# A change to a kernel

A Trainium2 kernel in Tile. Each change is traced through the code before it is run; then its result is given, and at the end why.

## The inputs

From the reference program:

~~~python
D_MODEL = 1024
BATCH = 1
SEQ = 256
DEPTH = 2
CHUNK = 64
N_A_LAYERS = max(1, DEPTH // 2)
N_B_LAYERS = DEPTH - N_A_LAYERS
GLA_HEADS = 4
GLA_DK = D_MODEL // 2 // GLA_HEADS
GLA_DV = D_MODEL // GLA_HEADS
GLA_GATE_RANK = 16
GLA_GATE_TAU = 16.0
GLA_HK = GLA_HEADS * GLA_DK
GLA_HV = GLA_HEADS * GLA_DV
GLA_IN = 2 * GLA_HK + 2 * GLA_HV + GLA_GATE_RANK
DIFF_HEADS = 8
DIFF_DH = D_MODEL // (2 * DIFF_HEADS)
DIFF_DV = 2 * DIFF_DH
DIFF_QK = DIFF_HEADS * DIFF_DH
Q_BLOCK = 128
REL_BUCKETS = 32
REL_MAX_DIST = 128
MOE_GROUPS = 4
MOE_EXPERTS_PER_GROUP = 4
MOE_EXPERTS = MOE_GROUPS * MOE_EXPERTS_PER_GROUP
MOE_TOPK = 2
MOE_FF = D_MODEL // 2
DEEPNORM_ALPHA = (2.0 * DEPTH) ** 0.25
DEEPNORM_BETA = (8.0 * DEPTH) ** -0.25
LN_EPS = 1e-5
NEG_INF = -1e30
kernel_name = 'hybrid_gla_diffattn_hmoe_yoco'
_drawn_inputs = setup_inputs
def setup_inputs(seed: int = 0) -> dict:
    key = jax.random.key(seed)
    ks = jax.random.split(key, 24)
    def nrm(k, shape, scale):
        return jax.random.normal(k, shape, jnp.float32) * scale
    D = D_MODEL
    return {
        'x': nrm(ks[0], (BATCH, SEQ, D), 1.0),
        'a_w_in': nrm(ks[1], (N_A_LAYERS, D, GLA_IN), D ** -0.5),
        'a_w_gate2': nrm(ks[2], (N_A_LAYERS, GLA_GATE_RANK, GLA_HK), GLA_GATE_RANK ** -0.5),
        'a_b_gate': nrm(ks[3], (N_A_LAYERS, GLA_HK), 0.1),
        'a_g_norm': 1.0 + nrm(ks[4], (N_A_LAYERS, GLA_HV), 0.02),
        'a_w_out': nrm(ks[5], (N_A_LAYERS, GLA_HV, D), GLA_HV ** -0.5 * DEEPNORM_BETA),
        'kv_w': nrm(ks[6], (D, 2 * DIFF_QK + DIFF_HEADS * DIFF_DV), D ** -0.5),
        'b_w_q': nrm(ks[7], (N_B_LAYERS, D, 2 * DIFF_QK), D ** -0.5),
        'b_lam_q1': nrm(ks[8], (N_B_LAYERS, DIFF_DH), 0.1),
        'b_lam_k1': nrm(ks[9], (N_B_LAYERS, DIFF_DH), 0.1),
        'b_lam_q2': nrm(ks[10], (N_B_LAYERS, DIFF_DH), 0.1),
        'b_lam_k2': nrm(ks[11], (N_B_LAYERS, DIFF_DH), 0.1),
        'b_g_sub': 1.0 + nrm(ks[12], (N_B_LAYERS, DIFF_DV), 0.02),
        'b_w_out': nrm(ks[13], (N_B_LAYERS, DIFF_HEADS * DIFF_DV, D), (DIFF_HEADS * DIFF_DV) ** -0.5 * DEEPNORM_BETA),
        'rel_table': nrm(ks[14], (REL_BUCKETS, DIFF_HEADS), 0.2),
        'moe_w_group': nrm(ks[15], (DEPTH, D, MOE_GROUPS), D ** -0.5),
        'moe_b_group': nrm(ks[16], (DEPTH, MOE_GROUPS), 0.01),
        'moe_w_router': nrm(ks[17], (DEPTH, D, MOE_EXPERTS), D ** -0.5),
        'moe_b_router': nrm(ks[18], (DEPTH, MOE_GROUPS, MOE_EXPERTS_PER_GROUP), 0.01),
        'moe_w_gate': nrm(ks[19], (DEPTH, MOE_EXPERTS, D, MOE_FF), D ** -0.5),
        'moe_w_up': nrm(ks[20], (DEPTH, MOE_EXPERTS, D, MOE_FF), D ** -0.5),
        'moe_w_down': nrm(ks[21], (DEPTH, MOE_EXPERTS, MOE_FF, D), MOE_FF ** -0.5 * DEEPNORM_BETA),
        'ln_g': 1.0 + nrm(ks[22], (DEPTH, 2, D), 0.02),
        'ln_b': nrm(ks[23], (DEPTH, 2, D), 0.02),
    }
def setup_inputs(seed=0):
    import zlib
    import numpy as np
    out = dict(_drawn_inputs(seed))
    spreads = {}
    factors = {'a_b_gate': 4.601,
     'a_g_norm': 7.799,
     'b_lam_k1': 8.0,
     'b_lam_q2': 8.0,
     'b_g_sub': 8.0,
     'moe_b_group': 7.457,
     'moe_b_router': 7.872}
    for name, (base, spread) in spreads.items():
        noise = np.random.default_rng([zlib.crc32(name.encode()), seed]).standard_normal(out[name].shape)
        drawn = base * np.exp(spread * noise) if base else spread * noise
        out[name] = jnp.asarray(drawn.astype(out[name].dtype))
    for name, factor in factors.items():
        out[name] = (out[name] * factor).astype(out[name].dtype)
    return out
~~~

## The kernel

This version passes the check below. Parts that the changes do not touch are left out, as marked.

~~~python
import contextlib
import math
import numpy as np
import concourse.bass as bass
import concourse.tile as tile
from concourse import mybir
from concourse._compat import with_exitstack
F32 = mybir.dt.float32
F32R = mybir.dt.float32r
I32 = mybir.dt.int32
AF = mybir.ActivationFunctionType
ALU = mybir.AluOpType
AX = mybir.AxisListType
PSUM = bass.MemoryType.PSUM
DRAM = bass.MemoryType.DRAM
D = 1024
S = 256
KC = D // 128
E = 16
FF = 512
ALPHA = math.sqrt(2.0)
EPS = 1e-5
LAM0 = 0.8 - 0.6 * math.exp(-0.3)
RING = 16
OFF = 1000.0
EARLY = 3
C_AN, C_M1, C_IND, C_IO, C_S4, C_ONE, C_SUM, C_EPS, C_ID, C_U = 0, 128, 256, 258, 322, 342, 343, 344, 345, 473
NCB = 345
P_G, P_B, P_GN, P_GS, P_WR = 0, 32, 64, 72, 73
NPB = 73 + 512
R_BR, R_LAM, R_BG = 0, 40, 296
@with_exitstack
def body(ctx, tc, x, w_in, wa_out, kv_w, wq, wb_out, wg, wu, wd, gate2, rows, rtab, lng, lnb, cblob, pblob, onehot, out):
    nc = tc.nc
    pe, act, dve, pool, sp = nc.tensor, nc.scalar, nc.vector, nc.gpsimd, nc.sync
    const = ctx.enter_context(tc.tile_pool(name="const", bufs=1))
    ringp = ctx.enter_context(tc.tile_pool(name="ring", bufs=RING))
    spare = ctx.enter_context(tc.tile_pool(name="spare", bufs=1))
    small = ctx.enter_context(tc.tile_pool(name="small", bufs=1))
    psum = ctx.enter_context(tc.tile_pool(name="psum", bufs=1, space=PSUM))
    dram = ctx.enter_context(tc.tile_pool(name="dram", bufs=1, space=DRAM))
    uid = [0]
    def nm(s):
        uid[0] += 1
        return f"{s}{uid[0]}"
    def pA():
        return psum.tile([128, 512], F32, tag="A", bufs=4, name=nm("pA"))
    def pB():
        return psum.tile([128, 512], F32, tag="B", bufs=2, name=nm("pB"))
    def pC():
        return psum.tile([128, 512], F32, tag="C", bufs=2, name=nm("pC"))
    def sm(shape, tag, dt=F32, bufs=2):
        return small.tile(shape, dt, tag=tag, bufs=bufs, name=nm(tag))
    act.preload_act_table_set("natural_log_exp_and_others")
    cb = const.tile([128, NCB], F32, name="cb")
    xa = const.tile([128, 2, D], F32, name="xa")
    for b in range(2):
        sp.dma_start(xa[:, b], x[0, b * 128:(b + 1) * 128])
    ident_r = const.tile([128, 128], F32R, name="ident_r")
    ident = ident_r.bitcast(F32)
    zero_r = const.tile([128, 1], F32R, name="zero_r")
    iota = cb[:, C_IO:C_IO + 64]
    pb = const.tile([128, NPB], F32, name="pb")
    rw = const.tile([1, R_LAM], F32, name="rw")
    lnr = const.tile([64, 256], F32R, name="lnr")
    sel_r = const.tile([64, 32], F32R, name="sel_r")
    ones_r = const.tile([128, 128], F32R, name="ones")
    ones = ones_r.bitcast(F32)
    cmp_ = const.tile([128, 10, 4, 4], F32, name="cmp")
    pool.memset(cmp_, 0.0)
    def newton(y, v, t):
        dve.tensor_mul(t, y, y)
        dve.scalar_tensor_tensor(t, t, -0.5, v, op0=ALU.mult, op1=ALU.mult)
        dve.scalar_tensor_tensor(y, t, 1.5, y, op0=ALU.add, op1=ALU.mult)
    def newton_rsqrt(v, shape, tag):
        y = sm(shape, tag + "y")
        t = sm(shape, tag + "t")
        dve.tensor_scalar(y.bitcast(I32), v.bitcast(I32), 1, None, op0=ALU.arith_shift_right)
        dve.tensor_scalar(y.bitcast(I32), y.bitcast(I32), -1, 0x5F3759DF, op0=ALU.mult, op1=ALU.add)
        for _ in range(3):
            newton(y, v, t)
        return y
    last_hi = [None]
    def split_w(pool_, t, k, scale=None):
        src = t[k // 4][:, k % 4]
        hi = pool_.tile([128, 512], F32R, tag="hi", bufs=3, name=nm("hi"))
        last_hi[0] = hi
        lo = pool_.tile([128, 512], F32R, tag="lo", bufs=2, name=nm("lo"))
        if scale is None:
            act.activation(hi, src, AF.Copy)
            dve.tensor_sub(lo, src, hi)
        else:
            act.activation(hi, src, AF.Copy, scale=scale)
            dve.scalar_tensor_tensor(lo, src, scale, hi, op0=ALU.mult, op1=ALU.subtract)
        return hi, lo
    def mm3(o, l, r, first, last, skip=False):
        pe.matmul(o, l[0], r[0], start=first, stop=False, skip_group_check=skip)
        pe.matmul(o, l[0], r[1], start=False, stop=False, skip_group_check=skip)
        pe.matmul(o, l[1], r[0], start=False, stop=last, skip_group_check=skip)
    def proj_tok(pool_, t, xs, evac=None, scale=None):
        ps = [pA(), pA()]
        ws = []
        def block(b, k):
            tk = slice(b * 128, b * 128 + 128)
            mm3(ps[b], [a[:, tk] for a in xs(k)], ws[k], k == 0, k == KC - 1)
# ... lines 106 to 117 left out
    def proj_T(pool_, t, x_, evac, side=iter(())):
        ps = [pA(), pA()]
        for k in range(KC):
            hi, lo = split_w(pool_, t, k)
            if k in (2, 5):
                next(side, None)
            for c in range(4):
                w = slice(c * 128, c * 128 + 128)
                o = ps[c // 2][:, (c % 2) * 256:(c % 2) * 256 + 256]
                mm3(o, (hi[:, w], lo[:, w]), (x_[0][:, k], x_[1][:, k]), k == 0 and c % 2 == 0, k == KC - 1, True)
        for j in range(2):
            evac(j, ps[j])
    def transposes(src, evac, kps=range(4), filler=0):
        for kp in kps:
            p = pC()
            for b in range(2):
                for kk in range(2):
                    k = 2 * kp + kk
                    mm = pe.transpose(p[:, kk * 256 + b * 128:kk * 256 + b * 128 + 128], src[:, b, k * 128:(k + 1) * 128], ident)
                if filler and kp == b == 0:
                    fill(filler, mm)
            evac(kp, p)
    def zero(p, start=True):
        return pe.matmul(p, zero_r.broadcast_to([128, 128]), zero_r.broadcast_to([128, 512]), start=start, stop=False, skip_group_check=True)
    def fill(n, after):
        p = pB()
        with tc.issue_after(getattr(after, "ins", after)):
            for i in range(n):
                zero(p)
    def split_T(hl):
        def ev(kp, p):
            pv = p.rearrange("p (k t) -> p k t", k=2)
            hi, lo = hl(kp)
            act.activation(hi, pv, AF.Copy)
            dve.tensor_sub(lo, pv, hi)
        return ev
    def bcast_row(r, tile_):
        p = tile_()
        for q in range(2):
            pe.matmul(p[:, q * 256:q * 256 + 256], sel_r[:, 2 * r + q:2 * r + q + 1].broadcast_to([64, 128]), lnr, start=True, stop=True)
        return p
    def add_branch(st, ps, b, h):
        v = xa[:, b, h * 512:(h + 1) * 512]
        dve.scalar_tensor_tensor(v, v, 1.0, ps, op0=ALU.mult, op1=ALU.add, accum_out=st[0][:, b, h:h + 1])
        act.activation(ps, v, AF.Square, accum_out=st[1][:, b, h:h + 1])
    def norm_stats():
        return sm([128, 2, 2], "lns"), sm([128, 2, 2], "lnq")
    def norm_mean(st):
        nd = sm([128, 2], "lnm")
        for b in range(2):
            dve.tensor_scalar(nd[:, b:b + 1], st[0][:, b, 0:1], st[0][:, b, 1:2], -1.0 / D, op0=ALU.add, op1=ALU.mult)
        return nd
    def norm_rstd(st, nd):
        a = sm([128, 2], "lna")
        dve.tensor_mul(a, nd, nd)
        dve.tensor_scalar(a, a, -EPS, None, op0=ALU.add)
        v = sm([128, 2], "lnv")
        for b in range(2):
            dve.tensor_scalar(v[:, b:b + 1], st[1][:, b, 0:1], st[1][:, b, 1:2], 1.0 / D, op0=ALU.add, op1=ALU.mult)
        dve.tensor_sub(v, v, a)
        y = sm([128, 2], "lny")
        act.activation(y, v, AF.Abs_reciprocal_sqrt)
        newton(y, v, a)
        return y
    def rsqrt_var(y, var):
        v, t = sm([128, 1], "lnv"), sm([128, 1], "lna")
        act.activation(y, var, AF.Abs_reciprocal_sqrt, bias=cb[:, C_EPS:C_EPS + 1])
        pool.tensor_scalar(v, var, EPS, None, op0=ALU.add)
        pool.tensor_scalar(t, y, v, y, op0=ALU.mult, op1=ALU.mult)
        pool.tensor_scalar(t, t, -0.5, 1.5, op0=ALU.mult, op1=ALU.add)
        pool.tensor_mul(y, y, t)
    def ring_slot():
        return ringp.tile([128, 2048], F32, tag="ring", name=nm("W"))
# ... lines 191 to 227 left out
    def spare_tile(i, shape, dt, name):
        return spare.tile(shape, dt, tag=f"x{i}", bufs=1, name=name)
    M0, M1 = [], []
    mix0 = tc.tile_pool(name="mix0", bufs=1)
    mp = mix0.__enter__()
    scr = spare_tile(2, [128, 2048], F32, "scr")
    jk = scr[:, 1280:1536]
# ... lines 235 to 244 left out
    def gate_loads():
        sp.dma_start(cb, cblob[:, 0:NCB])
        sp.dma_start(u_f, cblob[:, C_U:C_U + 128])
        sp.dma_start(lrw[:, :, 0:16], w_in[0, :, 3072:3088].rearrange("(k p) f -> p k f", p=128))
        for c in range(4):
            sp.dma_start(g2[32 * c:32 * c + 16], gate2[0])
        sp.dma_start(g2[16:17], rows[0:1, R_BG:R_BG + 512])
    head_cols = lambda h: [(w_in[0], h * 128, 128), (w_in[0], 512 + h * 128, 128), (w_in[0], 1024 + h * 256, 256)]
    u_r = const.tile([128, 128], F32R, name="u_r")
    W_h = [load_cols(head_cols(0), gate_loads)]
    tab = mp.tile([64, 1024], F32, tag="o", name="tab")
# ... lines 256 to 271 left out
    tvd = dram.tile([8, 384], F32, name="tvd")
# ... lines 273 to 286 left out
    def last_loads():
        late["m"].send([spare_tile(j, [128, 2048], F32, nm("W")) for j in (2, 0, 1)])
        next(late["m"])
    wrg, rowb = [], []
    def constants():
# ... lines 292 to 295 left out
        for layer in range(2):
            i = 2 * layer
            w = pb[:, P_WR + 256 * layer:P_WR + 256 * layer + 256].rearrange("p (k e) -> p k e", k=KC)
            t = const.tile([128, KC, 32], F32, name=f"wrg{layer}")
# ... lines 300 to 303 left out
            for j, a in enumerate((t, u)):
                dve.tensor_reduce(r[:, j], a[:, :, 0:20].rearrange("p k e -> p e k"), op=ALU.add, axis=AX.X)
            p = pC()
            pe.matmul(p[:, 0:40], ones, r.rearrange("p j e -> p (j e)"), start=True, stop=True)
            pe.matmul(p[:, 20:40], ones[0:1, :], rw[:, R_BR + 20 * layer:R_BR + 20 * layer + 20], start=False, stop=True, skip_group_check=True)
            rb = const.tile([128, 2, 20], F32, name=f"rowb{layer}")
            dve.tensor_copy(rb, p[:, 0:40].rearrange("p (j e) -> p j e", j=2))
            wrg.append(t)
            rowb.append(rb)
        p = pB()
        pe.matmul(p[0:8, 0:384], rt, oh32, start=True, stop=True)
        tv = g2[0:8, 0:384]
        dve.tensor_scalar(tv, p[0:8, 0:384], -1.0, None, op0=ALU.mult)
# ... lines 317 to 324 left out
        dve.tensor_scalar(ls[:, 3:4], ls[:, 2:3], -LAM0, None, op0=ALU.add)
        p = pB()
        pe.matmul(p[:, 0:1], ones[0:1, :], ls[:, 3:4], start=True, stop=True)
        nlam = sm([128, 1], "nlam", bufs=1)
        dve.tensor_copy(nlam, p[:, 0:1])
# ... lines 330 to 332 left out
    def residual(idx, dst):
        s = sm([128, 2, 2], "hsum2")
        for h in range(2):
            hs = slice(h * 512, h * 512 + 512)
            for i in range(2):
                p = bcast_row(8 * i + 2 * idx + h, pC)
                for b in range(2):
                    if i == 0:
                        dve.scalar_tensor_tensor(dst[:, b, hs], xa[:, b, hs], ALPHA, p, op0=ALU.mult, op1=ALU.mult)
                    else:
                        dve.scalar_tensor_tensor(dst[:, b, hs], p, ALPHA, dst[:, b, hs], op0=ALU.mult, op1=ALU.add, accum_out=s[:, b, h:h + 1])
                    yield
        m = sm([128, 2], "piv")
# ... lines 346 to 349 left out
    def out_norm(mp, layer, slots, xs, scale, xtf):
        st = norm_stats()
        pl = pB()
        for h in range(2):
            ps = proj_tok(mp, slots[h], xs, scale=scale)
            if h == 1:
                act.activation(sm([128, 2], "warm"), last_hi[0][:, 0:2], AF.Abs_reciprocal_sqrt, scale=0.0, bias=1.0)
            for b in range(2):
                add_branch(st, ps[b], b, h)
            for b in range(2):
                p = pC()
                for kk in range(4):
                    k = 4 * h + kk
                    pe.transpose(p[:, kk * 128:kk * 128 + 128], xa[:, b, k * 128:k * 128 + 128], ident)
                xt, src = xtf(h, b), p.rearrange("p (k t) -> p k t", k=4)
                if b == 0:
                    dve.tensor_copy(xt, src)
                else:
                    act.activation(xt, src, AF.Copy)
                for c in range(4):
                    pe.matmul(pl[32 * c:32 * c + 32, b * 128:b * 128 + 128], wrg[layer][:, 4 * h + c], xt[:, c], start=h == 0 and b == 0, stop=h == 1, skip_group_check=True)
        nd = norm_mean(st)
        lt = mp.tile([128, S], F32, tag="hi", bufs=3, name=nm("lt"))
        dve.tensor_copy(lt, pl[:, 0:256])
        rstd = norm_rstd(st, nd)
        pl = pB()
        for b in range(2):
            fold = pe.matmul(pl[:, b * 20:b * 20 + 20], lt[:, b * 128:b * 128 + 128], cb[:, C_S4:C_S4 + 20], start=True, stop=True)
        lg = sm([128, 10, 4], "lg")
        lgf = lg.rearrange("p g e -> p (g e)")
        for b in range(2):
            bs = slice(b * 20, b * 20 + 20)
            dve.scalar_tensor_tensor(lgf[:, bs], rowb[layer][:, 0], nd[:, b:b + 1], pl[:, bs], op0=ALU.mult, op1=ALU.add)
        for b in range(2):
            bs = slice(b * 20, b * 20 + 20)
            dve.scalar_tensor_tensor(lgf[:, bs], lgf[:, bs], rstd[:, b:b + 1], rowb[layer][:, 1], op0=ALU.mult, op1=ALU.add)
        return lg, rstd, nd, fold
    def moe(layer, M, lg, rstd, nd, fold, side=None):
        with tc.tile_pool(name=f"moe{layer}", bufs=1) as mp:
            xg_tiles = {}
            y = [[pA(), pA()], [pA(), pA()]]
            def warm(n, after):
                with tc.issue_after(getattr(after, "ins", after)):
                    for i in range(n):
                        after = zero(y[i // 2 % 2][i % 2], False)
            nr = sm([128, 1], "nr")
            pool.tensor_mul(nr, nd[:, 1:2], rstd[:, 1:2])
            act.activation(xa[:, 1], xa[:, 1], AF.Identity, scale=rstd[:, 1:2], bias=nr)
            pool.tensor_scalar(xa[:, 0], xa[:, 0], nd[:, 0:1], rstd[:, 0:1], op0=ALU.add, op1=ALU.mult)
            for b in range(2):
                for c in range(2):
                    zero(y[b][c])
            with tc.issue_after(fold.ins if hasattr(fold, "ins") else fold):
                for i in range(9):
                    zero(y[i // 2 % 2][i % 2])
            for i in range(4):
                if i:
                    dve.tensor_tensor(cmp_[:, :, i, 0:i], lg[:, :, 0:i], lg[:, :, i:i + 1].broadcast_to([128, 10, i]), op=ALU.is_ge)
                if i < 3:
                    dve.tensor_tensor(cmp_[:, :, i, i + 1:4], lg[:, :, i + 1:4], lg[:, :, i:i + 1].broadcast_to([128, 10, 3 - i]), op=ALU.is_gt)
            rank = sm([128, 10, 4], "rank", bufs=1)
            dve.tensor_reduce(rank, cmp_, op=ALU.add, axis=AX.X)
# ... lines 412 to 415 left out
            sel = sm([128, 2, 4, 4], "sel", F32R)
            dve.tensor_mul(sel, top, goh.unsqueeze(3).broadcast_to([128, 2, 4, 4]))
            sv = sel.rearrange("p b g e -> p b (g e)")
            pc = pB()
            pe.matmul(pc[0:1, 0:16], ones_r[:, 0:1], sv[:, 0], start=True, stop=False)
            pe.matmul(pc[0:1, 0:16], ones_r[:, 0:1], sv[:, 1], start=False, stop=True)
            pp = pC()
            pe.matmul(pp[:, 0:32], u_r, sel.rearrange("p b g e -> p (b g e)"), start=True, stop=True)
            mm = pe.matmul(pp[:, 16:32], ones_r, sv[:, 0], start=False, stop=True, skip_group_check=True)
            warm(3, mm)
            cnt = sm([1, E + 1], "cnt", I32)
            dve.tensor_reduce(cnt[:, E:E + 1], pc[0:1, 0:EARLY], op=ALU.max, axis=AX.X)
# ... lines 428 to 430 left out
            OH = {}
            def one_hot(g):
                OH[g] = mp.tile([128, 2, 4, 64], F32R, tag="OH", bufs=2, name=nm("OH"))
                for b in range(2):
                    dve.tensor_tensor(OH[g][:, b],
                                      posm[:, b, 4 * g:4 * g + 4].unsqueeze(2).broadcast_to([128, 4, 64]),
                                      iota.unsqueeze(1).broadcast_to([128, 4, 64]), op=ALU.is_equal)
            gcol, bcol = P_G + 16 * layer, P_B + 16 * layer
            def split_x(k, eng):
                t = mp.tile([128, 2, 2, 128], F32R, tag="xs", bufs=4, name=nm("xs"))
                x_ = xa[:, :, k * 128:k * 128 + 128]
                act.activation(t[:, 0], x_, AF.Copy)
                eng.tensor_sub(t[:, 1], x_, t[:, 0])
                return t
            def gather_group(g, xs=()):
                t = mp.tile([128, KC, 256], F32, tag="xg", bufs=1, name=nm("xg"))
                xs = list(xs)
                for k in range(KC):
                    if k % 2 == 0:
                        p = pC().rearrange("p (k s) -> p k s", k=2)
                    if k >= len(xs):
                        xs.append(split_x(k, dve))
                    for q in range(4):
                        pe.matmul(p[:, k % 2], xs[k][:, q // 2, q % 2], OH[g][:, q % 2].rearrange("p e s -> p (e s)"), start=q == 0, stop=q == 3)
                    if k % 2:
                        for i in range(2):
                            gc, bc = (pb[:, c + k - 1 + i:c + k + i] for c in (gcol, bcol))
                            if i:
                                act.activation(t[:, k - 1 + i], p[:, i], AF.Identity, scale=gc, bias=bc)
                            else:
                                dve.tensor_scalar(t[:, k - 1 + i], p[:, i], gc, bc, op0=ALU.mult, op1=ALU.add)
                xg_tiles[g] = t
            def combine():
                mx = sm([128, 10], "mx", bufs=1)
                dve.tensor_reduce(mx, lg, op=ALU.max, axis=AX.X)
                ex = sm([128, 10, 4], "ex", bufs=1)
                dve.tensor_sub(ex, lg, mx.unsqueeze(2).broadcast_to([128, 10, 4]))
                act.activation(ex, ex, AF.Exp)
                exv = ex.rearrange("p (b g) e -> p b g e", b=2)
                comb = sm([128, 2, 4, 4], "comb", bufs=1)
                dve.tensor_mul(comb, exv[:, :, 1:5], top)
                sg = sm([128, 2, 4], "sg")
                dve.tensor_reduce(sg, comb, op=ALU.add, axis=AX.X)
                s1 = sm([128, 2], "s1")
                dve.tensor_reduce(s1, exv[:, :, 0], op=ALU.add, axis=AX.X)
                dve.tensor_mul(sg, sg, s1.unsqueeze(2).broadcast_to([128, 2, 4]))
                dve.reciprocal(sg, sg)
                dve.tensor_mul(sg, sg, goh)
                dve.tensor_mul(comb, comb, sg.unsqueeze(3).broadcast_to([128, 2, 4, 4]))
                return comb.rearrange("p b g e -> p b (g e)")
            def s_prep(e, ohv, m, tag="st", bufs=2):
                w2 = mp.tile([128, 2, 2, m], F32, tag="ohw", bufs=2, name=nm("ohw"))
                for b in range(2):
                    dve.tensor_scalar(w2[:, b], ohv(b).unsqueeze(1).broadcast_to([128, 2, m]), cw[:, b, e:e + 1], None, op0=ALU.mult)
                p = pC()
                for b in range(2):
                    pe.transpose(p[0:2 * m, b * 128:b * 128 + 128], w2[:, b].rearrange("p d s -> p (d s)"), ident)
                st = mp.tile([128, S], F32R, tag=tag, bufs=bufs, name=nm("st"))[0:2 * m]
                dve.tensor_scalar(st, p[0:2 * m, 0:256], 0.0, None, op0=ALU.is_gt)
                ws = sm([128, 1], "w" + tag, bufs=bufs)
                jk = mp.tile([128, S], F32, tag="jk", bufs=1, name=nm("jk"))
                act.activation(jk[0:2 * m], p[0:2 * m, 0:256], AF.Copy, accum_out=ws[0:2 * m])
                return st, ws
            def gu_part(e, js, xg, p, nt):
                m, fw = 128 // nt, FF // nt
                for j in js:
                    w = M[e][0][j]
                    for kk in range(2):
                        k = 2 * j + kk
                        for c in range(nt):
                            mm = pe.matmul(p[c * m:c * m + m, 0:2 * fw].rearrange("p (g f) -> p g f", g=2), xg(k), w[:, :, kk, c * fw:c * fw + fw],
                                           start=k == 0, stop=k == KC - 1)
                return mm
            def act_part(p, nt, tag="hd"):
                fw = FF // nt
                sl = mp.tile([128, fw], F32, tag="sl", bufs=1, name=nm("sl"))
                act.activation(sl, p[:, 0:fw], AF.Silu)
                h = mp.tile([128, fw], F32, tag=tag, bufs=1, name=nm("hd"))
                dve.tensor_mul(h, sl, p[:, fw:2 * fw])
                return h
            def tr_part(h, nt, filler=0):
                n = 4 // nt
                pt = pC()
                for c in range(n):
                    mm = pe.transpose(pt[:, c * 128:c * 128 + 128], h[:, c * 128:c * 128 + 128], ident)
                warm(filler, mm)
                ht = mp.tile([128, n, 128], F32, tag="ht", bufs=2, name=nm("ht"))
                dve.tensor_copy(ht, pt[:, 0:n * 128].rearrange("p (c t) -> p c t", c=n))
                return ht
            def down_part(e, ht, ws, nt, filler=0):
                m, n, w = 128 // nt, 4 // nt, D // nt
                p = [pB(), pC()]
                for q in range(4):
                    for c in range(nt):
                        mm = pe.matmul(p[2 * c // nt][c * m:c * m + m, 0:w], ht[:, q % n, (q // n) * m:(q // n) * m + m], M[e][1][q // 2][:, q % 2, c * w:c * w + w],
                                  start=q == 0, stop=q == 3)
                warm(filler, mm)
                o = [mp.tile([128, 512], F32R, tag="o", bufs=2, name=nm("o"))[0:2 * m] for _ in range(2)]
                for c in range(nt):
                    h, f = 2 * c // nt, slice(c * w % 512, c * w % 512 + w)
                    src, a = p[h][c * m:c * m + m, 0:w], h * m
                    hi, lo = o[h][a:a + m, f], o[h][m - a:2 * m - a, f]
                    act.activation(hi, src, AF.Copy, scale=ws[a:a + m, 0:1])
                    dve.scalar_tensor_tensor(lo, src, ws[a:a + m, 0:1], hi, op0=ALU.mult, op1=ALU.subtract)
                return o
            def scatter(st, o, last):
                for b in range(2):
                    for c in range(2):
                        pe.matmul(y[b][c], st[:, b * 128:b * 128 + 128], o[c], start=False, stop=last, skip_group_check=True)
            def overflow(e, base, nt):
                m, w, n = 128 // nt, D // nt, KC // nt
                oh = mp.tile([128, 2, 64], F32, tag="ohx", bufs=1, name=nm("ohx"))
                pm = sm([128, 2], "pmx", bufs=1)
                dve.tensor_scalar(pm, posm[:, :, e], -float(base), None, op0=ALU.add)
                for b in range(2):
                    dve.tensor_scalar(oh[:, b], iota, pm[:, b:b + 1], None, op0=ALU.is_equal)
                p = pC()
                for b in range(2):
                    for c in range(nt):
                        mm = pe.matmul(p[c * m:c * m + m, 0:w], oh[:, b, 0:m], xa[:, b, c * w:c * w + w], start=b == 0, stop=b == 1)
                warm(3, mm)
                xr = mp.tile([128, w], F32, tag="o", bufs=2, name=nm("xr"))
                act.activation(xr, p[:, 0:w], AF.Copy)
                p = pC()
                for j in range(n):
                    mm = pe.transpose(p[:, j * 128:j * 128 + 128], xr[:, j * 128:j * 128 + 128], ident)
                warm(3, mm)
                xg = mp.tile([128, KC, m], F32, tag="o", bufs=2, name=nm("xgx"))
                xv = xg.rearrange("p (c j) m -> p j c m", j=n)
                gv, bv = (pb[:, c:c + KC].rearrange("p (c j) -> p j c", j=n).unsqueeze(3).broadcast_to([128, n, nt, m]) for c in (gcol, bcol))
                dve.tensor_mul(xv, p[:, 0:w].rearrange("p (j c m) -> p j c m", j=n, c=nt), gv)
                dve.tensor_add(xv, xv, bv)
                p = pB()
                warm(4, gu_part(e, range(4), lambda k: xg[:, k], p, nt))
                h = act_part(p, nt, "jk")
                st, ws = s_prep(e, lambda b: oh[:, b, 0:m], m, "sl", 1)
                scatter(st, down_part(e, tr_part(h, nt, 2), ws, nt, 8), True)
            def general(e):
                n = nc.values_load(cnt[0:1, e:e + 1], min_val=0, max_val=S)
                with tc.If(n > 64):
                    overflow(e, 64, 4)
                    with tc.If(n > 96):
                        overflow(e, 96, 2)
                        with tc.If(n > 160):
                            overflow(e, 160, 2)
                            with tc.If(n > 224):
                                overflow(e, 224, 4)
            xs0 = [split_x(k, pool) for k in range(4)]
            n = nc.values_load(cnt[0:1, E:E + 1], min_val=0, max_val=S)
            with tc.If(n > 64):
                cw = combine()
                for e in range(EARLY):
                    general(e)
            act.activation(sm([128, 2], "warm"), xs0[3][:, 0, 0, 0:2], AF.Exp, scale=0.0)
            one_hot(0)
            gather_group(0, xs0)
            cw = combine()
            prev = None
            for e in range(E):
                g = e // 4
                if e % 4 == 0 and e:
                    one_hot(g)
                    gather_group(g)
                sl4 = slice((e % 4) * 64, (e % 4) * 64 + 64)
                xg = lambda k, t=xg_tiles[g], s=sl4: t[:, k, s]
                p = pB()
                mm = gu_part(e, (0,), xg, p, 2)
                if prev is not None:
                    with tc.issue_after(getattr(mm, "ins", mm)):
                        ht = tr_part(prev[0], 2)
                mm = gu_part(e, (1,), xg, p, 2)
                if prev is not None:
                    with tc.issue_after(getattr(mm, "ins", mm)):
                        o = down_part(e - 1, ht, prev[2], 2)
                sp_ = s_prep(e, lambda b: OH[g][:, b, e % 4], 64)
                gu_part(e, (2, 3), xg, p, 2)
                if prev is not None:
                    scatter(prev[1], o, False)
                h = act_part(p, 2)
                if e >= EARLY:
                    general(e)
                prev = (h, *sp_)
                if e == 5:
                    xr = spare_tile(2, [128, 2, D], F32, "xr")
                    for _ in residual(2 * layer, xr):
                        pass
                    for b in range(2):
                        for h in range(2):
                            v = xr[:, b, h * 512:h * 512 + 512]
                            hi, lo = (mp.tile([128, 512], F32R, tag="o", bufs=2, name=nm("res")) for _ in range(2))
                            act.activation(hi, v, AF.Copy)
                            dve.tensor_sub(lo, v, hi)
                            for a in (hi, lo):
                                pe.matmul(y[b][h], ident_r, a, start=False, stop=False, skip_group_check=True)
                if e == 9 and layer:
                    gb = spare_tile(0, [128, 2, 2, 512], F32, "gb")
                    for i in range(2):
                        for h in range(2):
                            act.activation(gb[:, i, h], bcast_row(8 * i + 4 * layer + 2 + h, pC), AF.Copy)
                if e == 9 and side:
                    side()
            o = down_part(E - 1, tr_part(prev[0], 2), prev[2], 2)
            act.activation(sm([128, 2], "warm"), o[0][:, 0:2], AF.Abs_reciprocal_sqrt, scale=0.0, bias=1.0)
            scatter(prev[1], o, True)
            if layer == 0:
                p = pB()
                for i in range(25):
                    zero(p)
            mv, bn = sm([128, 2, 2], "mv"), sm([128, 2, 2, 6], "bn")
            hs = [slice(0, 512), slice(512, 1024)]
            rstd = [sm([128, 1], "rstd") for _ in range(2)]
            nd = sm([128, 2], "lnm")
            junk = lambda: mp.tile([128, 512], F32, tag="o", bufs=2, name=nm("junk"))
            sq, t = sm([128, 2, 2], "sq"), sm([128, 1], "lnt")
            aggr = None
            def sums(h):
                act.activation(junk(), y[1][h], AF.Copy, accum_out=sq[:, 0, h:h + 1])
                act.activation(junk(), y[1][h], AF.Square, accum_out=sq[:, 1, h:h + 1])
            for b in range(2):
                m, v = mv[:, b, 0:1], mv[:, b, 1:2]
                if b and layer:
                    sums(1)
                    pool.tensor_scalar(m, sq[:, 0, 0:1], sq[:, 0, 1:2], 1.0 / D, op0=ALU.add, op1=ALU.mult)
                    pool.tensor_scalar(v, sq[:, 1, 0:1], sq[:, 1, 1:2], 1.0 / D, op0=ALU.add, op1=ALU.mult)
                    pool.tensor_mul(t, m, m)
                    pool.tensor_sub(v, v, t)
                else:
                    with tc.issue_after(aggr) if b else contextlib.nullcontext():
                        for h in range(2):
                            dve.bn_stats(bn[:, b, h], y[b][h])
                    aggr = dve.bn_aggr(mv[:, b], bn[:, b].rearrange("p h s -> p (h s)"))
# ... lines 662 to 665 left out
            for b in range(2):
                if layer == 0:
                    nr = sm([128, 1], "nr")
                    pool.tensor_scalar(nr, mv[:, b, 0:1], rstd[b], -1.0, op0=ALU.mult, op1=ALU.mult)
                    dve.tensor_scalar(xa[:, b, hs[0]], y[b][0], mv[:, b, 0:1], rstd[b], op0=ALU.subtract, op1=ALU.mult)
                    act.activation(xa[:, b, hs[1]], y[b][1], AF.Identity, scale=rstd[b], bias=nr)
                else:
                    dve.tensor_scalar(nd[:, b:b + 1], mv[:, b, 0:1], -1.0, None, op0=ALU.mult)
                    for h in (range(2), (1, 0))[b]:
                        dve.scalar_tensor_tensor(xa[:, b, hs[h]], y[b][h], nd[:, b:b + 1], gb[:, 0, h], op0=ALU.add, op1=ALU.mult)
            if layer == 0:
                return
            def last(b, h):
                v = xa[:, b, hs[h]]
                dve.scalar_tensor_tensor(v, v, rstd[b], gb[:, 1, h], op0=ALU.mult, op1=ALU.add)
                (sp if h else act).dma_start(out[0, b * 128:b * 128 + 128, hs[h]], v)
            for b in range(2):
                for h in (range(2), (1, 0))[b]:
                    last(b, h)
    xhi = mp.tile([128, KC, S], F32R, tag="xhi", name="xThi")
    xlo = spare_tile(0, [128, KC, S], F32R, "xTlo")
    ps = [pB(), pB(), pC(), pC()]
    for b in range(2):
        for k in range(KC):
            pe.transpose(ps[2 * b + k // 4][:, k % 4 * 128:k % 4 * 128 + 128], xa[:, b, k * 128:(k + 1) * 128], id_f)
    for h in range(2):
        for b in range(2):
            ks, ts, pv = slice(4 * h, 4 * h + 4), slice(b * 128, b * 128 + 128), ps[2 * b + h].rearrange("p (k t) -> p k t", k=4)
            act.activation(xhi[:, ks, ts], pv, AF.Copy)
            dve.tensor_sub(xlo[:, ks, ts], pv, xhi[:, ks, ts])
    xs = lambda k: (xhi[:, k], xlo[:, k])
    lek = spare_tile(1, [128, 2, 2, 512], F32, "lek")
    la, ek = lek[:, 0], lek[:, 1]
    dec = sm([128, 4, 4], "dec", bufs=1)
    s = sm([128, 2], "hsum", bufs=1)
    def gate():
        pl = pB()
        for r in range(4):
            for c in range(4):
                k = 4 * (r // 2) + c
                pe.matmul(pl[32 * c:32 * c + 32, 0:256], lrw[:, k], xs(k)[r % 2].bitcast(F32), start=r == 0, stop=r == 3)
        lrT = jk
        dve.tensor_scalar(lrT, pl[:, 0:256], cb[:, C_ONE:C_ONE + 1], None, op0=ALU.add)
        yield
        pd = pC()
        for b in range(2):
            pe.matmul(pd[:, 16 + b:17 + b], lrT[:, b * 128:b * 128 + 128], cb[:, C_SUM:C_SUM + 1], start=True, stop=True)
        dve.tensor_copy(s, pd[:, 16:18])
        for b in range(2):
            pz = pB()
            pe.matmul(pz, lrT[:, b * 128:b * 128 + 128], g2, start=True, stop=True)
            act.activation(ek[:, b], pz, AF.Abs)
            act.activation(ek[:, b], ek[:, b], AF.Exp, scale=-1.0)
            act.activation(ek[:, b], ek[:, b], AF.Ln, bias=1.0)
            dve.scalar_tensor_tensor(la[:, b], pz, 0.0, ek[:, b], op0=ALU.min, op1=ALU.subtract)
            yield
        for b in range(2):
            p = pB()
            pe.matmul(p, cb[:, C_M1:C_M1 + 128], la[:, b], start=True, stop=True)
            act.activation(ek[:, b], p, AF.Exp)
            yield
        for h in range(4):
            for b in range(2):
                pe.matmul(pd[:, (h * 2 + b) * 2:(h * 2 + b) * 2 + 2], la[:, b, h * 128:h * 128 + 128], cb[:, C_IND:C_IND + 2], start=True, stop=True)
        act.activation(dec, pd[:, 0:16].rearrange("p (h c) -> p h c", h=4), AF.Exp)
    def head_proj(h, side=iter(())):
        pq, pk = pA(), [pA(), pA()]
        for k in range(KC):
            hi, lo = split_w(mp, W_h[h], k)
            mm3(pq[:, 0:256], (hi[:, 0:128], lo[:, 0:128]), (xhi[:, k], xlo[:, k]), k == 0, k == KC - 1)
            for b in range(2):
                tk = slice(b * 128, b * 128 + 128)
                mm3(pk[b][:, 0:384], (xhi[:, k, tk], xlo[:, k, tk]), (hi[:, 128:512], lo[:, 128:512]), k == 0, k == KC - 1)
            if 0 < k < 7:
                next(side, None)
        hq = mp.tile([128, 1024], F32, tag="hq", bufs=2, name=nm("hq"))
        qT = hq[:, 0:256]
        kd = hq[:, 256:512].rearrange("p (b f) -> p b f", b=2)
        v = hq[:, 512:1024].rearrange("p (b f) -> p b f", b=2)
        act.activation(qT, pq[:, 0:256], AF.Copy, scale=128 ** -0.5)
        for b in range(2):
            if h:
                dve.tensor_mul(kd[:, b], pk[b][:, 0:128], ek[:, b, h * 128:h * 128 + 128])
                act.activation(v[:, b], pk[b][:, 128:384], AF.Copy)
            elif b:
                dve.tensor_copy(kd[:, b], pk[b][:, 0:128])
                dve.tensor_copy(v[:, b], pk[b][:, 128:384])
            else:
                act.activation(kd[:, b], pk[b][:, 0:128], AF.Copy)
                act.activation(v[:, b], pk[b][:, 128:384], AF.Copy)
        if h == 0:
            for _ in side:
# ... lines 758 to 760 left out
    def head_scan(h, qT, kd, v):
        st = None
        po = pC()
        for b in range(2):
            pk = [pB(), pB()]
            for cc in range(2):
                rs = slice(cc * 64, cc * 64 + 64)
                pe.matmul(pk[cc][:, 0:256], kd[rs, b], v[rs, b], start=True, stop=True)
            for cc in range(2):
                c = 2 * b + cc
                ns = scr[:, c % 3 * 256:c % 3 * 256 + 256]
                if c == 0:
                    dve.tensor_copy(ns, pk[cc][:, 0:256])
                else:
                    dve.scalar_tensor_tensor(ns, st, dec[:, h, c:c + 1], pk[cc][:, 0:256], op0=ALU.mult, op1=ALU.add)
                st = ns
                pe.matmul(po[cc * 64:cc * 64 + 64, b * 256:b * 256 + 256], qT[:, c * 64:c * 64 + 64], ns, start=True, stop=True)
        act.activation(o_sb[:, :, h * 256:h * 256 + 256], po.rearrange("p (b d) -> p b d", b=2), AF.Copy)
    o_sb = None
    prev = None
    for h in range(4):
        cur = head_proj(h, gate() if h == 0 else iter(()))
        if h == 0:
            nlam, gsub = constants()
            o_sb = mp.tile([128, 2, D], F32, tag="o", name="o_sb")
        if prev is not None:
            head_scan(h - 1, *prev)
        prev = cur
        if h == 1:
            for b in range(2):
                pool.tensor_scalar(xa[:, b], xa[:, b], ALPHA, s[:, b:b + 1], op0=ALU.mult, op1=ALU.add)
    head_scan(3, *prev)
    ssq = sm([128, 2, 4], "ssq", bufs=1)
    for h in range(4):
        for b in range(2):
            act.activation(jk, o_sb[:, b, h * 256:h * 256 + 256], AF.Square, accum_out=ssq[:, b, h:h + 1])
    dve.tensor_scalar(ssq, ssq, 1.0 / 256, EPS, op0=ALU.mult, op1=ALU.add)
    rs_ = newton_rsqrt(ssq, [128, 2, 4], "gla")
    og = []
    srt = spare_tile(1, [128, 2, 2, 512], F32, "srt")
    for j in range(2):
        sr = srt[:, j]
        proj_tok(mp, W_r[j], xs, lambda b, p: act.activation(sr[:, b], p, AF.Silu))
        for b in range(2):
            for h in range(2 * j, 2 * j + 2):
                vv = o_sb[:, b, h * 256:h * 256 + 256]
                dve.scalar_tensor_tensor(vv, vv, rs_[:, b, h:h + 1], sr[:, b, (h % 2) * 256:(h % 2) * 256 + 256], op0=ALU.mult, op1=ALU.mult)
        if j == 0:
            late_loads()
            hl = [mp.tile([128, 4, S], F32R, tag="hq", bufs=2, name=nm("ogT")) for _ in range(2)]
        else:
            t = mp.tile([128, 2, 4, S], F32R, tag="xhi", name="ogT1")
# ... lines 813 to 816 left out
    xt0 = mp.tile([128, 2, 2, 4, 128], F32, tag="o", name="xt0")
    rt_ = out_norm(mp, 0, W_o0, ogs, lambda k: pb[:, P_GN + k:P_GN + k + 1], lambda h, b: xt0[:, h, b])
    mix0.__exit__(None, None, None)
    def flip():
        T1 = late["T1"]
        late["T"] = T = spare_tile(0, [128, 8, 256], F32, "T")
        for q in range(4):
            p = pC()
            pe.matmul(p, cb[:, C_AN:C_AN + 128], T1[:, 2 * q:2 * q + 2].rearrange("p h j -> p (h j)"), start=True, stop=True)
            act.activation(T[:, 2 * q:2 * q + 2].rearrange("p h j -> p (h j)"), p, AF.Copy)
        pool.memset(T[0:64, :, 192:256], 1e30)
    moe(0, M0, *rt_, flip)
    with tc.tile_pool(name="mix1", bufs=1) as mp:
        xhi = mp.tile([128, KC, S], F32R, tag="xhi", name="x1Thi")
        xlo = mp.tile([128, KC, S], F32R, tag="xlo", name="x1Tlo")
        def affine_T(kp, p):
            f = mp.tile([128, 2, 256], F32, tag="sc", bufs=2, name=nm("f"))
            for kk in range(2):
                k = 2 * kp + kk
                g, bb = pb[:, P_G + 8 + k:P_G + 9 + k], pb[:, P_B + 8 + k:P_B + 9 + k]
                pk = p[:, kk * 256:kk * 256 + 256]
                act.activation(xhi[:, k], pk, AF.Identity, scale=g, bias=bb)
                if kk:
                    act.activation(f[:, kk], pk, AF.Identity, scale=g, bias=bb)
                else:
                    dve.tensor_scalar(f[:, kk], pk, g, bb, op0=ALU.mult, op1=ALU.add)
            dve.tensor_sub(xlo[:, 2 * kp:2 * kp + 2], f, xhi[:, 2 * kp:2 * kp + 2])
# ... lines 844 to 847 left out
        def proj_v(j):
            proj_tok(mp, late["v"][j], xs, lambda b, p: act.activation(v[:, b, j * 512:j * 512 + 512], p, AF.Copy))
# ... lines 850 to 853 left out
        def scores(hp, qk):
            res = []
            for hh in range(2):
# ... lines 857 to 859 left out
                for b in range(2):
                    n = 128 * (b + 1)
                    p = pB()
                    sc = mp.tile([128, 2, 256], F32, tag="sc", bufs=2, name=nm("sc"))
# ... lines 864 to 877 left out
            return res
        def pv_T(ws, tile_):
            pt = pC()
            for c in range(3):
                pe.transpose(pt[:, c * 128:c * 128 + 128], ws[:, c], ident)
            wt = tile_()
            dve.tensor_copy(wt, pt[:, 0:384].rearrange("p (c q) -> p c q", c=3))
            return wt
        def pv_sums(hp, wts):
            po = pA()
            for hh in range(2):
                h = 2 * hp + hh
                wt = wts[hh]()
                hs = slice(h * 128, h * 128 + 128)
                o0, o1 = po[:, hh * 128:hh * 128 + 128], po[:, 256 + hh * 128:256 + hh * 128 + 128]
                pe.matmul(o0, wt[:, 0], v[:, 0, hs], start=True, stop=True)
                pe.matmul(o1, wt[:, 1], v[:, 0, hs], start=True, stop=False)
                pe.matmul(o1, wt[:, 2], v[:, 1, hs], start=False, stop=True)
            return po
# ... lines 897 to 911 left out
        ws = []
        for hp in range(4):
            qk = mp.tile([128, 4, S], F32, tag="qk", bufs=1, name=nm("qk"))
# ... lines 915 to 920 left out
        wtq = mp.tile([128, 2, 3, 128], F32, tag="qk", name="wtq")
        wts = [pv_T(w, lambda i=i: wtq[:, i]) for i, w in enumerate(ws[2])]
        proj_v(1)
        wts += [pv_T(w, lambda: mp.tile([128, 3, 128], F32, tag="sc", bufs=2, name=nm("wt"))) for w in ws[3]]
        ohi = mp.tile([128, KC, S], F32R, tag="xhi", name="og1Thi")
        olo = mp.tile([128, KC, S], F32R, tag="xlo", name="og1Tlo")
# ... lines 927 to 932 left out
        xtq = mp.tile([128, 2, 4, 128], F32, tag="qk", name="xtq")
        xt1 = lambda h, b: xtq[:, b] if h else mp.tile([128, 4, 128], F32, tag="sc", bufs=2, name=nm("xts"))
        rt_ = out_norm(mp, 1, late["o"], lambda k: (ohi[:, k], olo[:, k]), lambda k: gsub[:, 0:1], xt1)
    moe(1, M1, *rt_)
def _rel_onehot():
    rel = np.arange(-255, 129, dtype=np.int64)
    n = np.abs(rel)
    large = np.where(n < 12, 8, 0)
    for lo, v in ((12, 9), (16, 10), (23, 11), (32, 12), (46, 13), (64, 14), (91, 15)):
        large = np.where(n >= lo, v, large)
    bucket = np.where(rel > 0, 16, 0) + np.where(n < 8, n, large)
    oh = np.zeros((32, 384), np.float32)
    oh[bucket, np.arange(384)] = 1.0
    return oh
# ... lines 947 to 960 left out
def kernel(**inputs):
# ... lines 962 to 981 left out
    for name, v in arrs:
        v = np.ascontiguousarray(v)
        arrays[f"in_{name}_dram"] = v
        args.append(nc.dram_tensor(f"in_{name}_dram", v.shape, mybir.dt.from_np(v.dtype), kind="ExternalInput").ap())
    args.append(nc.dram_tensor("out_0_dram", (1, S, D), F32, kind="ExternalOutput").ap())
# ... lines 987 to 991 left out
~~~

## The check

Each version is built for the chip and then run in the instruction-level simulator with its race detector on. The run must end, and the outputs must be finite and agree with the reference within bounds. A version can fail by a data race, a semaphore race, a deadlock, NaN or inf, wrong values, a read of memory that it has not written, or a refusal by the build. The simulator fills memory that was never written with NaN and refuses most reads of bytes that still belong to an earlier tile. Tile gives a tile its slot at its first write; tiles of one tag take their slots in the order in which the code first writes them, while other ready work may be reordered; a deadlock over slots is found when the kernel is built.

## Change 1, to the kernel above

~~~diff
--- before.py
+++ after.py
@@ -478,18 +478,19 @@
                 dve.tensor_mul(sg, sg, goh)
                 dve.tensor_mul(comb, comb, sg.unsqueeze(3).broadcast_to([128, 2, 4, 4]))
                 return comb.rearrange("p b g e -> p b (g e)")
-            def s_prep(e, ohv, m, tag="st", bufs=2):
-                w2 = mp.tile([128, 2, 2, m], F32, tag="ohw", bufs=2, name=nm("ohw"))
+            def s_prep(e, ohv, nt, tag="st", bufs=2):
+                m = 128 // nt
+                w2 = mp.tile([128, 2, nt, m], F32, tag="ohw", bufs=2, name=nm("ohw"))
                 for b in range(2):
-                    dve.tensor_scalar(w2[:, b], ohv(b).unsqueeze(1).broadcast_to([128, 2, m]), cw[:, b, e:e + 1], None, op0=ALU.mult)
+                    dve.tensor_scalar(w2[:, b], ohv(b).unsqueeze(1).broadcast_to([128, nt, m]), cw[:, b, e:e + 1], None, op0=ALU.mult)
                 p = pC()
                 for b in range(2):
-                    pe.transpose(p[0:2 * m, b * 128:b * 128 + 128], w2[:, b].rearrange("p d s -> p (d s)"), ident)
-                st = mp.tile([128, S], F32R, tag=tag, bufs=bufs, name=nm("st"))[0:2 * m]
-                dve.tensor_scalar(st, p[0:2 * m, 0:256], 0.0, None, op0=ALU.is_gt)
+                    pe.transpose(p[:, b * 128:b * 128 + 128], w2[:, b].rearrange("p d s -> p (d s)"), ident)
+                st = mp.tile([128, S], F32R, tag=tag, bufs=bufs, name=nm("st"))
+                dve.tensor_scalar(st, p[:, 0:256], 0.0, None, op0=ALU.is_gt)
                 ws = sm([128, 1], "w" + tag, bufs=bufs)
                 jk = mp.tile([128, S], F32, tag="jk", bufs=1, name=nm("jk"))
-                act.activation(jk[0:2 * m], p[0:2 * m, 0:256], AF.Copy, accum_out=ws[0:2 * m])
+                act.activation(jk, p[:, 0:256], AF.Copy, accum_out=ws)
                 return st, ws
             def gu_part(e, js, xg, p, nt):
                 m, fw = 128 // nt, FF // nt
@@ -519,24 +520,23 @@
                 return ht
             def down_part(e, ht, ws, nt, filler=0):
                 m, n, w = 128 // nt, 4 // nt, D // nt
-                p = [pB(), pC()]
+                p = pB()
                 for q in range(4):
                     for c in range(nt):
-                        mm = pe.matmul(p[2 * c // nt][c * m:c * m + m, 0:w], ht[:, q % n, (q // n) * m:(q // n) * m + m], M[e][1][q // 2][:, q % 2, c * w:c * w + w],
+                        mm = pe.matmul(p[c * m:c * m + m, 0:w], ht[:, q % n, (q // n) * m:(q // n) * m + m], M[e][1][q // 2][:, q % 2, c * w:c * w + w],
                                   start=q == 0, stop=q == 3)
                 warm(filler, mm)
-                o = [mp.tile([128, 512], F32R, tag="o", bufs=2, name=nm("o"))[0:2 * m] for _ in range(2)]
-                for c in range(nt):
-                    h, f = 2 * c // nt, slice(c * w % 512, c * w % 512 + w)
-                    src, a = p[h][c * m:c * m + m, 0:w], h * m
-                    hi, lo = o[h][a:a + m, f], o[h][m - a:2 * m - a, f]
-                    act.activation(hi, src, AF.Copy, scale=ws[a:a + m, 0:1])
-                    dve.scalar_tensor_tensor(lo, src, ws[a:a + m, 0:1], hi, op0=ALU.mult, op1=ALU.subtract)
-                return o
-            def scatter(st, o, last):
-                for b in range(2):
-                    for c in range(2):
-                        pe.matmul(y[b][c], st[:, b * 128:b * 128 + 128], o[c], start=False, stop=last, skip_group_check=True)
+                hi, lo = (mp.tile([128, w], F32R, tag="o", bufs=2, name=nm("o")) for _ in range(2))
+                act.activation(hi, p[:, 0:w], AF.Copy, scale=ws)
+                dve.scalar_tensor_tensor(lo, p[:, 0:w], ws, hi, op0=ALU.mult, op1=ALU.subtract)
+                return hi, lo
+            def scatter(st, o, nt, last):
+                m, w = 128 // nt, D // nt
+                for i in range(2):
+                    for b in range(2):
+                        for c in range(nt):
+                            rs, f = slice(c * m, c * m + m), c * w % 512
+                            pe.matmul(y[b][2 * c // nt][:, f:f + w], st[rs, b * 128:b * 128 + 128], o[i][rs], start=False, stop=last and i == 1, skip_group_check=True)
             def overflow(e, base, nt):
                 m, w, n = 128 // nt, D // nt, KC // nt
                 oh = mp.tile([128, 2, 64], F32, tag="ohx", bufs=1, name=nm("ohx"))
@@ -563,8 +563,8 @@
                 p = pB()
                 warm(4, gu_part(e, range(4), lambda k: xg[:, k], p, nt))
                 h = act_part(p, nt, "jk")
-                st, ws = s_prep(e, lambda b: oh[:, b, 0:m], m, "sl", 1)
-                scatter(st, down_part(e, tr_part(h, nt, 2), ws, nt, 8), True)
+                st, ws = s_prep(e, lambda b: oh[:, b, 0:m], nt, "sl", 1)
+                scatter(st, down_part(e, tr_part(h, nt, 2), ws, nt, 8), nt, True)
             def general(e):
                 n = nc.values_load(cnt[0:1, e:e + 1], min_val=0, max_val=S)
                 with tc.If(n > 64):
@@ -602,10 +602,10 @@
                 if prev is not None:
                     with tc.issue_after(getattr(mm, "ins", mm)):
                         o = down_part(e - 1, ht, prev[2], 2)
-                sp_ = s_prep(e, lambda b: OH[g][:, b, e % 4], 64)
+                sp_ = s_prep(e, lambda b: OH[g][:, b, e % 4], 2)
                 gu_part(e, (2, 3), xg, p, 2)
                 if prev is not None:
-                    scatter(prev[1], o, False)
+                    scatter(prev[1], o, 2, False)
                 h = act_part(p, 2)
                 if e >= EARLY:
                     general(e)
@@ -631,7 +631,7 @@
                     side()
             o = down_part(E - 1, tr_part(prev[0], 2), prev[2], 2)
             act.activation(sm([128, 2], "warm"), o[0][:, 0:2], AF.Abs_reciprocal_sqrt, scale=0.0, bias=1.0)
-            scatter(prev[1], o, True)
+            scatter(prev[1], o, 2, True)
             if layer == 0:
                 p = pB()
                 for i in range(25):
~~~

### Trace

1. The hunks in order.
- `s_prep`: the argument `m` becomes `nt`; `w2` (tag "ohw") becomes `[128, 2, nt, m]`; the transposes, `st`, `jk` and `ws` cover all 128 partitions of a pC tile.
- `down_part`: one `pB()` replaces `[pB(), pC()]`; `hi` and `lo` become two `[128, w]` tiles of tag "o", each written by one instruction.
- `scatter`: takes `nt`; loops over i (hi, lo), b and c, with row slices `rs` of `st` and `o[i]` and column slices of `y[b][2 * c // nt]` (tag A banks).
- `overflow`, the expert loop and the tail pass `nt` (or 2) to `s_prep` and `scatter`.

2. `s_prep` shapes. With nt=2, m=64 and `w2` is `[128, 2, 2, 64]`, the old shape, and 2m was already 128. With nt=4, m=32 and `w2[:, b]` flattens to 128 columns, so the transpose output fills 128 partitions. Row c*m+s of `p` holds slot s for every c. `st`, `ws` and `jk` are written on all 128 partitions before `down_part` reads `ws` whole. "ohw" stays at 2*128*4 = 1024 bytes per slot, and `st` at 256*4 = 1024 bytes under "st" or "sl".

3. Slots of tag B in the expert loop. Trip e=0: `p = pB()` takes slot 0, with no `down_part`. Trip e=1: the gate-up tile takes one slot, and the `down_part` tile needs the other, which `act_part` of e=0 frees. Trips e=8 and e=15 repeat this. The old `down_part` also took one `pB()` at this point, so the B count is unchanged and one C tile fewer is taken. In `overflow`, the gate-up `p` is released by `act_part` before `down_part` needs a slot. No cycle appears.

4. Accumulation in the single `down_part` bank. Does `start=q == 0` for c=1 clear the bits of c=0? The Trainium skill page "PSUM — Partial Sum Buffer" states that a first matmul clears the bank only on the 32-partition quadrants it writes. With nt=2, c=0 writes partitions 0–63 and c=1 writes 64–127, columns 0:512. With nt=4 each c owns one quadrant, columns 0:256. The groups are disjoint. The stationary operands `ht[:, q % n, ...]` all start at partition 0 with 128 rows, so these are column tiles, which that page allows into one bank together.

5. Evacuation. `act.activation(hi, p[:, 0:w], AF.Copy, scale=ws)` reads all 128 partitions, all written in step 4. The DVE instruction takes one PSUM tensor, the pointer scalar `ws` and `hi`, all starting at partition 0, and waits for `hi` through its read. `hi` and `lo` are at most 2048 bytes and take the two "o" slots. In `overflow` those slots belong to `xr` and `xgx`, whose readers (the transposes and `gu_part`) come earlier. The warm-up line `o[0][:, 0:2]` reads `hi`, fully written.

6. Values of `scatter`. With nt=2, w=512: c=0 gives rs=0:64, f=0, target `y[b][0]`; c=1 gives rs=64:128, f=0, target `y[b][1]`. Rows 0:64 of `o[i]` hold output columns 0:512 and rows 64:128 hold 512:1024, matching the targets. With nt=4, w=256: c=0 goes to `y[b][0][:, 0:256]`, c=1 to `y[b][0][:, 256:512]`, c=2 to `y[b][1][:, 0:256]`, c=3 to `y[b][1][:, 256:512]`. i=0 adds hi and i=1 adds lo. All use `start=False` onto banks that `zero(y[b][c])` wrote across 128 partitions and 512 columns, so they accumulate. `st[rs]` and `o[i][rs]` share a start partition of 0, 32, 64 or 96. The arithmetic equals the old sum.

7. Row tiles, nt=4. The old `scatter` always started its operands at partition 0. The new one slices them, and the Trainium skill page "TensorE: Matmul & The Clock Gate" states that K=32 slices at partitions 32i land in distinct row groups and run concurrently, starting a few nanoseconds apart. The issue order for i=0, b=0 is:
- c=0: rows 0–31, bank `y[0][0]`, 128 output partitions.
- c=1: rows 32–63, bank `y[0][0]`, the same 128 partitions.
- c=2: rows 64–95, bank `y[0][1]`.
- c=3: rows 96–127, bank `y[0][1]`.
c=0 and c=1 are adjacent matmuls from different row tiles of one tiling mode into the same bank and the same four quadrants; so are c=2 and c=3. The PSUM page states that two such writes raise a collision, and that different columns of a bank do not avoid one. Does anything order them? The column ranges 0:256 and 256:512 are disjoint. Tile gives two TensorE instructions queue order only, which covers start and end but not overlap. No semaphore or drain stands between the two lines. The pattern recurs for b=1 and for i=1.

8. Row tiles, nt=2. The order is c=0 into `y[0][0]` (rows 0–63), c=1 into `y[0][1]` (rows 64–127), then `y[1][0]` and `y[1][1]`, then i=1 repeats. Each bank is only ever written from one row tile within the call, and neighbours use different banks. The neighbours outside the call (`zero`, `gu_part`, the residual matmuls) are full 128-row matmuls, a different tiling mode, and the Trainium skill does not say that this pairing collides. The main path shows no certain fault.

9. Is the nt=4 path run? It sits in `overflow(e, 64, 4)` under `tc.If(n > 64)`. 256 tokens with two experts each give 512 assignments over 16 experts, a mean of 32. `moe_b_group` and `moe_b_router` are scaled to about 0.08 against logits of order 1, a modest skew. An expert above 64 in one of two layers needs token representations that are correlated enough; the printed lines cannot fix the count. The `hsum`/`piv` lines that touch the residual are partly left out and are not relied on. If no count exceeds 64, the colliding pairs are built but never executed.

10. F32R operands. The sliced matmuls use float32r `st` and `o[i]` with K=64 or K=32 and row starts up to 96. The start partitions satisfy the 0/32/64/96 rule; the Trainium skill does not say whether float32r restricts row tiles, so a refusal remains a possibility without support from the code.

11. Weighing. Values, slots and first writes close in steps 2 to 6. The one fault followed to its end is step 7: unordered row-tile writes into one PSUM bank, certain whenever any expert exceeds 64 tokens. The several nested overflow tiers and the `EARLY` handling point to a path that these inputs reach. A build refusal from step 10 ranks below it. The forecast is a PSUM bank conflict between the c=0 and c=1 matmuls of `scatter` with nt=4.

Verdict before the run: it fails with a data race (chance of passing: 38 in 100).

### Result

The version failed with a data race.

~~~text
PsumBankConflict: PSUM bank conflict (core 0): PE WRITE(pA2262_12372) and the earlier PE WRITE(pA2262_12372) both use PSUM bank 7, partitions 0-31, and nothing orders them: the earlier instruction is PE instruction #2862 and engine PE is only synchronized with PE instructions through #2853. PSUM collision: two Tensor Engine matmuls from different row tiles (stationary operands at SBUF partitions 0 and 32, tiling mode 32x128) write the same PSUM bank quadrant (partitions 0-127 and 0-127) without ordering. The PE array runs different row tiles of one tiling mode concurrently; on trn2 this is NRT error 1004 (PSUM_COLLISION) at 4 or more fp32 columns per matmul and silently wrong sums at 1-2 columns.
Prior Instruction I-19928 :  PE Matmult wait:S[Activation_49]>=950 out=[dt.float32@pA2262_12372_set:[[512, 128], [1, 256]]] in=[dt.float32r@o3542_19924_set:[[256, 32], [1, 256]], dt.float32r@st3536_19888_set:[[256, 32], [1, 128]]] start_tensor_calc=False stop_tensor_calc=False tile_size=(32, 128) tile_position=(0, 0) 
Current Instruction I-19929 :  PE Matmult out=[dt.float32@pA2262_12372_set+256:[[512, 128], [1, 256]]] in=[dt.float32r@o3542_19924_set+8192:[[256, 32], [1, 256]], dt.float32r@st3536_19888_set+8192:[[256, 32], [1, 128]]] start_tensor_calc=False stop_tensor_calc=False tile_size=(32, 128) tile_position=(32, 0) 
~~~

## Trying a fix

Step 7 found this: I-19928 and I-19929 are its c=0 and c=1 writes, row tiles 0 and 32, into pA2262_12372, bank 7, with PE synchronized only through #2853. A repair must leave each bank one row tile; zero-filled halves let 64-row scatters do that.

~~~diff
--- before.py
+++ after.py
@@ -527,15 +527,20 @@
                                   start=q == 0, stop=q == 3)
                 warm(filler, mm)
-                hi, lo = (mp.tile([128, w], F32R, tag="o", bufs=2, name=nm("o")) for _ in range(2))
-                act.activation(hi, p[:, 0:w], AF.Copy, scale=ws)
-                dve.scalar_tensor_tensor(lo, p[:, 0:w], ws, hi, op0=ALU.mult, op1=ALU.subtract)
+                hi, lo = (mp.tile([128, 512], F32R, tag="o", bufs=2, name=nm("o")) for _ in range(2))
+                step = 128 if nt == 2 else m
+                for a in range(0, 128, step):
+                    rs, f = slice(a, a + step), a // m * w % 512
+                    act.activation(hi[rs, f:f + w], p[rs, 0:w], AF.Copy, scale=ws[rs])
+                    dve.scalar_tensor_tensor(lo[rs, f:f + w], p[rs, 0:w], ws[rs], hi[rs, f:f + w], op0=ALU.mult, op1=ALU.subtract)
+                    if nt == 4:
+                        for t in (hi, lo):
+                            dve.tensor_scalar(t[rs, w - f:2 * w - f], p[rs, 0:w], 0.0, None, op0=ALU.mult)
                 return hi, lo
             def scatter(st, o, nt, last):
-                m, w = 128 // nt, D // nt
                 for i in range(2):
                     for b in range(2):
-                        for c in range(nt):
-                            rs, f = slice(c * m, c * m + m), c * w % 512
-                            pe.matmul(y[b][2 * c // nt][:, f:f + w], st[rs, b * 128:b * 128 + 128], o[i][rs], start=False, stop=last and i == 1, skip_group_check=True)
+                        for c in range(2):
+                            rs = slice(c * 64, c * 64 + 64)
+                            pe.matmul(y[b][c], st[rs, b * 128:b * 128 + 128], o[i][rs], start=False, stop=last and i == 1, skip_group_check=True)
             def overflow(e, base, nt):
                 m, w, n = 128 // nt, D // nt, KC // nt
~~~

Each `y[b][c]` now takes scatters only from row tile 64*c. For nt=4 both 32-row blocks carry the same slots, and the zeroed halves keep their columns apart, so the sums hold. Tag "o" still holds two tiles of 2048 bytes. The added partition-sliced writes start at 0, 32, 64 or 96. The remaining risk is a fault in the deeper overflow tiers, hidden by this early stop; it lowers the chance only moderately. Chance of passing: 85 in 100.

The patched version passed the check.

The pass confirms that 64-row scatters over zero-filled halves remove the conflict; how deep the overflow tiers ran is not shown, and the patched version was not run on a chip. The patch cures the fault. For nt=4 it gives up the 32-row scatters and the single `hi` and `lo` writes, and leaves `scatter`'s `nt` unused. "A repair must leave each bank one row tile" is too strong: a wait between the two writes would also do.

## Why change 1 failed

The rule comes from the Trainium skill page "PSUM — Partial Sum Buffer": different row tiles of one tiling mode may not write one bank and quadrant at the same time, and software has to order them. A chip meets the fault too: on that page such overlapping writes of 4 or more fp32 columns, here 256, end in error 1004 (not run here). Before the change every `scatter` operand started at partition 0, so all its writes came from one row tile and queue order was enough.

The trace in hindsight. Step 7 decided it.

Step 9 could not fix the expert counts, and step 11 guessed that the overflow path is reached; the failing run reached an nt=4 `overflow` call. Step 10's doubt closes for the builder: float32r row slices were accepted, in the same loop that includes start 96. Step 8 left open nt=2 row tiles next to matmuls of another tiling mode; the patched version keeps those 64-row slices and the check accepted them, which settles nothing about the chip.

To carry over. When a change slices matmul operands by partition so that they start at 32, 64 or 96, list the target PSUM bank of each matmul in issue order, for every tiling value including those in conditional paths. Two row tiles of one tiling mode writing one bank and quadrant can collide even at disjoint columns, unless something beyond queue order, such as a wait, orders them.
